# A change to a kernel

A Trainium2 kernel in Tile. Each change is traced through the code before it is run; then its result is given, and at the end why.

## The inputs

From the reference program:

~~~python
D_MODEL = 1024
BATCH = 1
SEQ = 256
DEPTH = 2
CTX_LEN = 256
GRID_W = 64
HEAD_DIM = 64
ROPE_BASE = 10000.0
EPS = 1e-6
BLOCK = 128
DIFF_HEADS = D_MODEL // (2 * HEAD_DIM)
DIFF_V_DIM = 2 * HEAD_DIM
HY_WIDTH = D_MODEL
HY_BANDS = 16
HY_EMB_DIM = 1 + 2 * HY_BANDS
HY_FF = 64
HY_FAST_DECAY = 0.3
HY_SLOW_DECAY = 1.5
HY_TARGET = 1e-2
SHORT_CONV = 3
SWA_Q_HEADS = D_MODEL // HEAD_DIM
SWA_KV_HEADS = 4
SWA_GROUP = SWA_Q_HEADS // SWA_KV_HEADS
WINDOW = 128
N_BRANCH = 3
N_EXPERTS = 16
D_EXPERT = 1024
CAPACITY_FACTOR = 2
IN_WIDTHS = (DIFF_HEADS * 2 * HEAD_DIM, DIFF_HEADS * 2 * HEAD_DIM, DIFF_HEADS * DIFF_V_DIM,
             3 * HY_WIDTH, SWA_Q_HEADS * HEAD_DIM, SWA_KV_HEADS * HEAD_DIM, SWA_KV_HEADS * HEAD_DIM,
             N_BRANCH * D_MODEL)
D_IN = sum(IN_WIDTHS)
kernel_name = "hybrid_diffattn_hyena_swa_ecmoe_dit"
_drawn_inputs = setup_inputs
def setup_inputs(seed: int = 0) -> dict:
    key = jax.random.key(seed)
    ks = jax.random.split(key, 28)
    D, L = D_MODEL, DEPTH
    def nrm(k, shape, s):
        return jax.random.normal(k, shape, jnp.float32) * s
    return {
        'x': nrm(ks[0], (BATCH, SEQ, D), 1.0),
        'c': nrm(ks[1], (BATCH, D), 1.0),
        'ctx': nrm(ks[2], (BATCH, CTX_LEN, D), 1.0),
        'c_ctx': nrm(ks[3], (D,), 1.0),
        'w_mod': nrm(ks[4], (L, D, 6 * D), 0.5 * D ** -0.5),
        'b_mod': nrm(ks[5], (L, 6 * D), 0.02),
        'norm1_g': 1.0 + nrm(ks[6], (L, D), 0.02),
        'norm2_g': 1.0 + nrm(ks[7], (L, D), 0.02),
        'w_in': nrm(ks[8], (L, D, D_IN), D ** -0.5),
        'diff_lambda': nrm(ks[9], (L, 4, HEAD_DIM), 0.1),
        'diff_subln_g': 1.0 + nrm(ks[10], (L, DIFF_V_DIM), 0.02),
        'hy_conv_w': nrm(ks[11], (L, SHORT_CONV, 3 * HY_WIDTH), SHORT_CONV ** -0.5),
        'hy_conv_b': nrm(ks[12], (L, 3 * HY_WIDTH), 0.02),
        'hy_ff_w1': nrm(ks[13], (L, HY_EMB_DIM, HY_FF), HY_EMB_DIM ** -0.5),
        'hy_ff_b1': nrm(ks[14], (L, HY_FF), 0.02),
        'hy_ff_w2': nrm(ks[15], (L, HY_FF, HY_FF), HY_FF ** -0.5),
        'hy_ff_b2': nrm(ks[16], (L, HY_FF), 0.02),
        'hy_ff_w3': nrm(ks[17], (L, HY_FF, 2 * HY_WIDTH), HY_FF ** -0.5),
        'hy_sin_freq': 1.0 + nrm(ks[18], (L, HY_FF), 0.02),
        'hy_bias': nrm(ks[19], (L, HY_WIDTH), 1.0),
        'swa_sink': nrm(ks[20], (L, SWA_Q_HEADS), 0.5),
        'w_branch': nrm(ks[21], (L, N_BRANCH, D, D), D ** -0.5),
        'w_out': nrm(ks[22], (L, D, D), D ** -0.5),
        'router_w': nrm(ks[23], (L, D, N_EXPERTS), D ** -0.5),
        'moe_w1': nrm(ks[24], (L, N_EXPERTS, D, D_EXPERT), D ** -0.5),
        'moe_w3': nrm(ks[25], (L, N_EXPERTS, D, D_EXPERT), D ** -0.5),
        'moe_w2': nrm(ks[26], (L, N_EXPERTS, D_EXPERT, D), D_EXPERT ** -0.5),
        'final_g': 1.0 + nrm(ks[27], (D,), 0.02),
    }
def setup_inputs(seed=0):
    import zlib
    import numpy as np
    out = dict(_drawn_inputs(seed))
    spreads = {}
    factors = {'norm1_g': 4.652,
     'norm2_g': 6.616,
     'diff_lambda': 6.986,
     'diff_subln_g': 64.0,
     'hy_conv_b': 4.914,
     'hy_ff_b1': 8.0,
     'hy_ff_b2': 8.0,
     'hy_sin_freq': 8.0,
     'swa_sink': 8.0,
     'final_g': 9.661}
    for name, (base, spread) in spreads.items():
        noise = np.random.default_rng([zlib.crc32(name.encode()), seed]).standard_normal(out[name].shape)
        drawn = base * np.exp(spread * noise) if base else spread * noise
        out[name] = __import__('jax').numpy.asarray(drawn.astype(out[name].dtype))
    for name, factor in factors.items():
        out[name] = (out[name] * factor).astype(out[name].dtype)
    return out
~~~

## The kernel

This version passes the check below. Parts that the changes do not touch are left out, as marked.

~~~python
import math
from collections import deque
from contextlib import ExitStack
import numpy as np
import concourse.bass as bass
import concourse.tile as tile
from concourse import mybir
from concourse._compat import with_exitstack
F32 = mybir.dt.float32
F32R = mybir.dt.float32r
BF = mybir.dt.bfloat16
I32 = mybir.dt.int32
# ... lines 13 to 15 left out
D = 1024
KT = 8
T = 256
L = 2
# ... lines 20 to 27 left out
O_DQ, O_DK, O_DV, O_HY, O_SQ, O_SK, O_SV, O_GT = 0, 1024, 2048, 3072, 6144, 7168, 7424, 7680
# ... lines 29 to 31 left out
BUFS = {"a16": 9, "a4": 8, "a2": 8, "a1": 3, "t": 24}
def constants():
    f = np.float32
    ident = np.eye(128, dtype=f)
    tok = np.arange(T)
    row = (tok // GRID_W).astype(f)
    col = (tok % GRID_W).astype(f)
    inv = np.power(f(10000.0), -np.arange(16, dtype=f) / f(16)).astype(f)
    ang = np.stack([row[:, None] * inv, col[:, None] * inv], axis=1).astype(np.float64)
    c, s = np.cos(ang), np.sin(ang)
    rc = np.stack([c, c], axis=2).reshape(T, HD).T
    rs = np.stack([-s, s], axis=2).reshape(T, HD).T
    ropec = np.concatenate([rc, rc], axis=0).astype(f)
    ropes = np.concatenate([rs, rs], axis=0).astype(f)
    iota1 = np.broadcast_to(np.arange(1, CAP + 1, dtype=f), (128, CAP))
    cst = np.concatenate([ident, ropec, ropes, iota1], axis=1)
    tri = (np.arange(128)[:, None] < np.arange(128)[None, :]).astype(f)
    q = np.arange(T)[:, None]
    k = np.arange(T)[None, :]
    msk = np.where(np.abs(k - q) <= WINDOW, 0.0, -1e30).astype(f)
    cst2 = np.concatenate([tri, msk[:128], msk[128:]], axis=1)
    t = np.arange(T, dtype=np.float64)
    w = (2.0 * np.arange(T) + 1.0) * math.pi / 512.0
    fc, fs = np.cos(t[:, None] * w[None, :]), np.sin(t[:, None] * w[None, :])
    dft = np.stack([fc, fs, fc.T / 256.0, fs.T / 256.0])
    dft = dft.reshape(4, 2, 128, 256).transpose(2, 0, 1, 3).astype(f)
    tl = np.linspace(0.0, 1.0, T, dtype=f)[:, None]
    wl = (f(2.0 * math.pi) * np.arange(T, dtype=f)[:, None] / f(T)).astype(f)
    fb = np.linspace(1e-4, 15, 16, dtype=f)[None, :]
    a = (fb * wl).astype(np.float64)
    emb = np.concatenate([tl.astype(np.float64), np.cos(a), -np.sin(a)], axis=-1).T.astype(f)
    dl = np.abs(np.linspace(math.log(1e-2) / 0.3, math.log(1e-2) / 1.5, D, dtype=f))
    dec = np.exp((-tl * dl).astype(np.float64)).astype(f)
    return {"cst": cst, "cst2": cst2, "dft": dft, "emb": emb, "dec": dec}
class Arena:
    def __init__(self):
        self.free = []
        self.owed = 0
    def grow(self, slab):
        for i in range(8):
            self.free.append((slab, i))
    def alloc(self, task=None):
        if task is not None:
            task.used += 1
            assert task.used <= task.need
            self.owed -= 1
        slab, i = self.free.pop(0)
        return Slot(self, task, slab, i)
class Slot:
    def __init__(self, arena, task, slab, i):
        self.arena, self.task, self.slab, self.i = arena, task, slab, i
        self.ap = slab[:, i, :]
    def v(self, *shape):
        n = int(np.prod(shape))
        ap = self.ap[:, 0:n]
        if len(shape) == 1:
            return ap
        names = "abcd"[:len(shape)]
        kw = {c: m for c, m in zip(names[1:], shape[1:])}
        return ap.rearrange(f"p ({' '.join(names)}) -> p {' '.join(names)}", **kw)
    def drop(self):
        self.arena.free.append((self.slab, self.i))
        if self.task is not None:
            self.task.used -= 1
            self.arena.owed += 1
# ... lines 97 to 140 stand in the diff
class Kernel:
    def __init__(self, ctx, tc, A, out, dbg=None, layers=L, stop=None):
        self.tc, self.nc, self.A, self.out, self.dbg = tc, tc.nc, A, out, dbg or {}
        self.layers, self.stop = layers, stop
        self.cnt = 0
        self.one = ctx.enter_context(tc.tile_pool(name="one", bufs=1))
        self.pool = ctx.enter_context(tc.tile_pool(name="rot", bufs=1))
        self.ps = ctx.enter_context(tc.tile_pool(name="ps", bufs=1, space=bass.MemoryType.PSUM))
# ... lines 149 to 155 stand in the diff
        self.cnt += 1
        return self.pool.tile(shape, dt, name=f"{name}_{self.cnt}", tag=tag, bufs=BUFS[tag])
    def keep(self, shape, dt=F32, name="k"):
        self.cnt += 1
        return self.one.tile(shape, dt, name=f"{name}_{self.cnt}")
    def bank(self, shape, tag="b"):
        self.cnt += 1
# ... lines 163 to 170 stand in the diff
        self.mm(out, ah, bl, False, False)
# ... lines 172 to 177 stand in the diff
    def vcopy(self, out, in_):
        self.nc.vector.tensor_copy(out, in_)
    def copy(self, out, in_):
        self.flip ^= 1
# ... lines 182 to 216 left out
    def setup(self):
# ... lines 218 to 227 left out
        xt = self.sb("a16", [128, 4, D], name="xtok")
# ... lines 229 to 232 left out
        self.modc = [self.keep([128, 6, KT, 2], name=f"mod{l}") for l in range(L)]
        self.mod_raw = {}
        for i in range(4):
            t = self.sb("a16", [128, 2, 2 * D], name="wm0")
# ... lines 237 to 241 left out
        for l in range(L):
# ... lines 243 to 245 left out
            for src in (A["b_mod"][l], A["norm1_g"][l], A["norm2_g"][l], A["hy_bias"][l], A["hy_conv_b"][l],
                        A["diff_subln_g"][l], A["final_g"]):
                v = src.rearrange("(k p) -> k p", p=128)
                n = v.shape[0]
# ... lines 250 to 252 left out
            rows.append((ra, rb, r))
# ... lines 254 to 277 left out
        self.sc = self.keep([128, KT, 32], name="sc")
        nc.vector.memset(self.sc, 0.0)
        for s in range(2):
            self.ts(self.sc[:, :, s], cT[:, s * 8:(s + 1) * 8], 0.5, None, OP.mult)
        xT = self.sb("a16", [128, KT, 512], name="xT")
# ... lines 283 to 303 left out
        for l in range(L):
# ... lines 305 to 311 left out
            self.prm.append(dict(bmod=q[:, 0:48], n1=q[:, 48:56], n2=q[:, 56:64], hyb=q[:, 64:72],
# ... lines 313 to 325 left out
        self.nlam = self.keep([128, L], name="nlam")
        self.gsub = self.keep([128, L], name="gsub")
        for l in range(L):
            li = 0.8 - 0.6 * math.exp(-0.3 * l)
# ... lines 330 to 339 stand in the diff
    def sq_add(self, pss, x, k, nt):
        sq = self.sb("a2", [128, nt * 128], name="sq")
        self.nc.scalar.activation(sq, x, AF.Square)
        for i in range(nt):
            self.mm(pss[:, i:i + 1], sq[:, i * 128:(i + 1) * 128], self.ones[:, 0:1], k == 0 and i == 0, k == KT - 1 and i == nt - 1)
    def bcast_rows(self, r, nt):
        p = self.bank([128, nt * 128])
        for i in range(nt):
            dg = self.sb("a1", [128, 128], name="dg")
            self.ts(dg, self.ident, r[:, i:i + 1], None, OP.mult)
            self.mm(p[:, i * 128:(i + 1) * 128], self.ones, dg, True, True)
        rb = self.sb("a2", [128, nt * 128], name="rb")
        self.vcopy(rb, p)
        return rb
    def mod_load(self, l, v, k):
# ... lines 355 to 374 stand in the diff
        o = self.modc[l][:, v].rearrange("p (c i) s -> p c i s", i=2)
# ... lines 376 to 382 stand in the diff
        self.stt(m, m, 1.0, g[:, :, None].to_broadcast([128, KT, 2]), OP.add, OP.mult)
    def mod_rest(self):
        for l, v in ((0, 2), (0, 3), (0, 4), (0, 5), (1, 0), (1, 1), (1, 2), (1, 3), (1, 4), (1, 5)):
            yield from self.mod_vec(l, v)
            if v in (1, 4):
                self.mod_G(l, v)
            if (l, v) == (0, 4):
                self.router_prep(0)
            if (l, v) == (1, 4):
                self.router_prep(1)
    def router_prep(self, l):
        if l == 0:
            self.gw, self.cr = {}, {}
        ns = 2 if l < L - 1 else 1
# ... lines 397 to 399 left out
        for s in range(ns):
            self.tt(gw[:, s], self.wr[:, l], self.modc[l][:, 4, :, s:s + 1].to_broadcast([128, KT, NE]), OP.mult)
            for k in range(KT):
                sh = self.sb("a1", [128, 128], name="shb")
                self.ts(sh, self.ones, self.modc[l][:, 3, k, s:s + 1], None, OP.mult)
                self.mm(p[:, s], sh, self.wr[:, l, k, :], k == 0, k == KT - 1)
        self.vcopy(cr, p)
        self.gw[l], self.cr[l] = gw, cr
    def dft_consts(self):
        t = self.sb("a16", [128, 2, 4, 2, 256], F32R, name="dfth")
# ... lines 410 to 414 left out
    def sin_layer(self, p, l, j):
# ... lines 416 to 422 left out
        c2 = float((np.array(2 * math.pi - c1, np.float32).view(np.uint32) & np.uint32(0xFFFFF000)).view(np.float32))
# ... lines 424 to 430 left out
    def filter(self, l):
        nc, A = self.nc, self.A
        emb = self.sb("a1", [33, 256], name="emb")
        nc.scalar.dma_start(emb, A["emb"])
        w12 = self.sb("a1", [64, 2, 64], name="w12")
        nc.scalar.dma_start(w12[0:33, 0], A["hy_ff_w1"][l])
# ... lines 437 to 448 stand in the diff
        def part(i):
            return fs[:, i, :].rearrange("p (a c) -> p a c", a=2)
        for hf in range(D // W):
            c0 = hf * W
            w3 = part(0)[0:64]
            nc.scalar.dma_start(w3, A["hy_ff_w3"][l].rearrange("f (d c) -> f d c", d=2)[:, :, c0:c0 + W])
            dec = part(1)
            nc.scalar.dma_start(dec, A["dec"].rearrange("(a p) c -> p a c", p=128)[:, :, c0:c0 + W])
            h = [part(2), part(3)]
            for tt in range(2):
                for d in range(2):
# ... lines 460 to 473 stand in the diff
            for j, op in enumerate((OP.add, OP.subtract)):
                hs = part(4 + j)
                if j == 0:
                    nc.vector.memset(h[1][0:1, 0, :], 0.0)
                self.tt(hs, h[0], h[1], op)
# ... lines 479 to 484 stand in the diff
                    for tt in range(2):
# ... lines 486 to 492 stand in the diff
        lo = self.sb("a16", [128, KT, nt], F32R, name="hlo")
        m = self.modc[l]
        for k in range(KT):
            x = self.sb("a2", [128, nt], name="hx")
# ... lines 497 to 515 left out
    def run_blocks(self, bl, nl, ahead=2):
        ns = 0
        for j, b in enumerate(bl):
            while ns < min(j + ahead, len(bl)):
# ... lines 520 to 522 left out
                    self.load_block(bl[nl])
                    nl += 1
            if b.pre:
                b.pre()
# ... lines 527 to 538 stand in the diff
        self.nc.vector.stream_shuffle(sh, v, mask=SWAP)
        self.tt(sh, sh, self.ropes, OP.mult, self.nc.gpsimd)
        self.tt(v, v, self.ropec, OP.mult)
        self.tt(v, v, sh, OP.add)
    def turn(self, w, task):
# ... lines 544 to 548 left out
        o = self.bg.arena.alloc(task)
# ... lines 550 to 552 left out
    def diff_task(self, l, h, q, k, vr, nq):
        return lambda task: self.diff_gen(task, l, h, q, k, vr, nq)
    def diff_gen(self, task, l, h, q, k, vr, nq):
        nc = self.nc
        ar = self.bg.arena
        p = self.bank([128, 4, 128])
        for i in range(4):
            self.tr(p[:, i], vr.ap[:, i * 128:(i + 1) * 128])
        vr.drop()
# ... lines 562 to 568 stand in the diff
            k0, n = (0, 512) if t < 2 else (256, 256)
            P, sm, nm = [], self.tiny(2), self.tiny(2)
            for m in range(2):
                p = self.bank([128, n])
                r = slice(m * 64, m * 64 + 64)
                self.mm(p, q.ap[r, t * 128:(t + 1) * 128], k.ap[r, k0:k0 + n], True, True)
                nc.vector.reduce_max(nm[:, m:m + 1], p, axis=AX.X, negate=True)
                e = ar.alloc(task)
                nc.scalar.activation(e.ap[:, 0:n], p, AF.Exp, bias=nm[:, m:m + 1], accum_out=sm[:, m:m + 1])
                P.append(e)
# ... lines 579 to 588 left out
        def pv(t, w):
            n, wt = w.n, w.v(w.n, 128)
            p = self.bank([128, 128])
            for i in range(n):
                self.mm(p, wt[:, i], vt[:, 4 - n + i], i == 0, i == n - 1)
            w.drop()
            self.vcopy(y[:, t], p)
# ... lines 596 to 634 stand in the diff
        nc = self.nc
        ar = self.bg.arena
        n = 512 if t < 2 else 256
        W = []
        for hh in range(2):
            hd = l * 16 + g * 8 + hh * 4 + m
            sk, nsk = self.sink[:, hd:hd + 1], self.nsink[:, hd:hd + 1]
            r = slice(hh * 64, hh * 64 + 64)
            qs = q.ap[r, t * 128:(t + 1) * 128]
            p = self.bank([128, n])
            if t < 2:
                self.mm(p[:, 0:256], self.identb, self.mask[:, t], True, False)
                self.mm(p[:, 0:256], qs, k[r, 0:256], False, True)
                self.mm(p[:, 256:512], qs, k[r, 256:512], True, True)
            else:
                self.mm(p, qs, k[r, 256:512], True, True)
# ... lines 651 to 653 left out
            w = ar.alloc(task)
            w.n = n // 128
            e = w.ap[:, 0:n]
            nc.scalar.activation(e, p, AF.Exp, bias=nm, accum_out=sm)
            nc.scalar.activation(es, sk, AF.Exp, bias=nm)
            self.tt(sm, sm, es, OP.add)
# ... lines 660 to 681 stand in the diff
        sl = self.bg.slot()
        u = sl.v(ns, 256)
        self.nc.scalar.activation(u, pv, AF.Identity, bias=b[:, ci:ci + 1], scale=w[:, 1, ci:ci + 1])
        self.stt(u[:, :, 1:], pv[:, :, :-1], w[:, 0, ci:ci + 1], u[:, :, 1:], OP.mult, OP.add)
        self.stt(u[:, :, :-1], pv[:, :, 1:], w[:, 2, ci:ci + 1], u[:, :, :-1], OP.mult, OP.add)
        return sl
    def hyena_task(self, l, c, u3, ns):
        return lambda task: self.hyena_gen(task, l, c, u3, ns)
    def hyena_gen(self, task, l, c, u3, ns):
        nc = self.nc
        ar = self.bg.arena
# ... lines 693 to 699 stand in the diff
                self.tr(p[:, tt, s], uv[:, s, tt * 128:(tt + 1) * 128])
        uh = self.sb("a2", [128, 2, ns * 128], F32R, name="uh")
        ul = self.sb("a2", [128, 2, ns * 128], F32R, name="ul")
# ... lines 703 to 709 stand in the diff
            p = self.bank([128, 2, ns * 128])
            for ft in range(2):
                sl = slice(ft * 128, (ft + 1) * 128)
# ... lines 713 to 719 stand in the diff
        for (ja, jb, op) in ((0, 1, OP.subtract), (1, 0, OP.add)):
            sa, sb = ar.alloc(task), ar.alloc(task)
            a, b = sa.v(2, ns, 128), sb.v(2, ns, 128)
            self.tt(a, U[0], Kb[ja], OP.mult)
            self.tt(b, U[1], Kb[jb], OP.mult)
            self.tt(a, a, b, op, nc.gpsimd)
            yh = self.sb("a2", [128, 2, ns, 128], F32R, name="yh")
            yl = self.sb("a2", [128, 2, ns, 128], F32R, name="yl")
            self.split(yh, yl, a)
# ... lines 729 to 735 stand in the diff
            for ft in range(2):
                for j in range(2):
                    yh, yl = Yc[j]
                    ch, cl = self.dft[2 + j]
                    self.mm3(p[:, s], (yh[:, ft, s], yl[:, ft, s]), (ch[:, ft], cl[:, ft]), n == 0, n == 3)
                    n += 1
        self.stt(uv, uv, self.prm[l]["hyb"][:, c:c + 1], p, OP.mult, OP.add)
# ... lines 743 to 749 stand in the diff
        nq = 4 if full else 2
        nt = nq * 128
        ns = nq // 2
        bl = []
        win = A["w_in"][l]
        st = {}
        def H():
            return self.h
        def add(srcs, hl, n, evac, pre=None):
            bl.append(Block(srcs, hl, n, evac, pre))
        def cols(w, c0, n=128):
            return [((slice(0, 128), slice(0, KT), slice(0, n)), w.rearrange("(k p) n -> p k n", p=128)[:, :, c0:c0 + n])]
        def newY(b):
            def f():
                self.Y[l, b] = self.sb("a16", [128, KT, nt], name="Y")
            return f
        def ev_q(key, n, scale):
            def f(p):
                r = self.bg.slot()
                self.acopy(r.ap[:, 0:n], p, scale=scale)
# ... lines 770 to 787 stand in the diff
                def ev_v(p, h=h):
# ... lines 789 to 802 stand in the diff
                    t = self.sb("a16", [128, 2, KT, nt], F32R, name="yb")
                    self.yb = (t[:, 0], t[:, 1])
                y = self.Y.pop((l, b))
                for k in range(KT):
                    self.split(self.yb[0][:, k], self.yb[1][:, k], y[:, k], nc.gpsimd if k % 2 else None)
            for j in range(KT):
                def ev_g(p):
                    g = self.bg.slot()
                    nc.scalar.activation(g.ap[:, 0:nt], p, AF.Tanh, scale=0.5)
                    st["g"] = g
# ... lines 813 to 818 stand in the diff
                    else:
                        self.stt(g, g, 1.0, p, OP.add, OP.mult)
                        self.tt(o, o, g, OP.add, nc.gpsimd)
                    sl.drop()
                add(cols(win, O_GT + b * D + j * 128), H, nt, ev_g, pre if j == 0 else None)
                w = A["w_branch"][l, b]
                if b < 2:
                    srcs = cols(w, j * 128)
                else:
                    v = w.rearrange("(g hh m d) n -> g hh d m n", g=2, hh=2, m=4)
                    srcs = [((slice(hh * 64, hh * 64 + 64), slice(g * 4, g * 4 + 4), slice(0, 128)),
                             v[g, hh][:, :, j * 128:(j + 1) * 128]) for g in range(2) for hh in range(2)]
                add(srcs, lambda: self.yb, nt, ev_b)
        def swa_in():
            for j in range(2):
                def ev_sv(p, j=j):
                    if j == 0:
                        self.svt = [self.sb("a2", [128, 4, 128], name="svt") for _ in range(2)]
                    vr = self.bg.slot()
# ... lines 838 to 842 left out
                    self.vcopy(self.svt[j], q)
                add(cols(win, O_SV + j * 128), H, 512, ev_sv)
            for g in range(2):
                def ev_sk(p, g=g):
# ... lines 847 to 849 left out
                    st["sk", g] = r
                add(cols(win, O_SK + g * 128), H, 512, ev_sk, newY(2) if g == 0 else None)
                for m in range(4):
                    def ev_s(p, g=g, m=m):
                        ev_q("sq", nt, 0.125)(p)
                        q = st.pop("sq")
                        for t in range(nq):
# ... lines 857 to 867 stand in the diff
                self.xT = self.sb("a16", [128, KT, 512], name="xT")
                nc.gpsimd.dma_start(self.xT, self.spill)
                self.mg = tuple(self.sb("a16", [128, KT, nt], F32R, name="mg") for _ in range(2))
            else:
                t = self.sb("a16", [128, 2, KT, nt], F32R, name="mg")
                self.mg = (t[:, 0], t[:, 1])
            for k in range(KT):
# ... lines 875 to 881 stand in the diff
                for s in range(ns):
                    sl = slice(s * 256, s * 256 + 256)
                    self.stt(self.xT[:, j, sl], p[:, sl], self.modc[l][:, 2, j, s:s + 1], self.xT[:, j, sl], OP.mult, OP.add)
                self.sq_add(self.pss, self.xT[:, j, 0:nt], j, nq)
            add(cols(A["w_out"][l], j * 128), lambda: self.mg, nt, ev_o, pre_out if j == 0 else None)
        return bl
    def moe(self, l):
        nc, A = self.nc, self.A
        nq = 4 if l < L - 1 else 2
        ns = nq // 2
        M = 32 * ns
        NC = 128 // M
        N = D // NC
        nf = N // 128
        mod = self.modc[l]
        chunks = []
        for e in range(NE):
            for n in ("moe_w1", "moe_w3", "moe_w2"):
                for hf in range(2):
                    chunks.append(A[n][l, e].rearrange("(k p) n -> p k n", p=128)[:, hf * 4:hf * 4 + 4, :])
        self.mw = []
        self.mused = 0
        def fill(room):
            while len(self.mw) < min(len(chunks), self.mused + room):
                t = self.sb("a16", [128, 4, D], name="mw")
                nc.sync.dma_start(t, chunks[len(self.mw)])
                self.mw.append(t)
        def body():
            xT = self.xT
            r = self.tiny(nq)
            self.rsqrt(r, self.pss[:, 0:nq], nq, 1.0 / D)
            p = self.bank([128, nq, NE])
            for t in range(nq):
                for k in range(KT):
                    self.mm(p[:, t], xT[:, k, t * 128:(t + 1) * 128], self.gw[l][:, t // 2, k], k == 0, k == KT - 1)
            aff = self.sb("a1", [128, 2, ns, NE], name="aff")
            for t in range(nq):
                self.stt(aff[:, t % 2, t // 2], p[:, t], r[:, t:t + 1], self.cr[l][:, t // 2], OP.mult, OP.add)
            mx = self.tiny(nq)
# ... lines 921 to 934 left out
            xr = [self.sb("a16", [128, nq, D], F32R, name="xr") for _ in range(2)] if l < L - 1 else None
            if xr is None:
                x2 = self.sb("a16", [128, 2, nq, D], F32R, name="xr")
                xr = [x2[:, 0], x2[:, 1]]
            todo = [(t, hf) for t in range(nq) for hf in range(2)]
            def xrow():
                t, hf = todo.pop(0)
# ... lines 942 to 948 left out
            for _ in range(4):
# ... lines 950 to 964 left out
            self.mm(p[:, 0], self.tri, mb16[:, 0], True, True)
            self.mm(p[:, 1], self.onesb, mb16[:, 0], True, False)
            self.mm(p[:, 1], self.tri, mb16[:, 1], False, True)
            self.stt(mt, p, 1.0, mt, OP.add, OP.mult)
            while todo:
                xrow()
            S = [self.sb("a4", [128, 2, 512], F32R, name="S") for _ in range(ns)]
# ... lines 972 to 978 left out
            def gather(g):
                xg[g] = [self.sb("a4", [128, 4, 4, M], name="xg") for _ in range(2)]
                for k2 in range(4):
                    p = self.bank([128, 2, ns, 128])
                    for kk in range(2):
                        k = k2 * 2 + kk
                        for s in range(ns):
                            for i in range(2):
                                for h in range(2):
                                    self.mm(p[:, kk, s], xr[h][:, s * 2 + i, k * 128:(k + 1) * 128],
                                            S[s][:, i, g * 128:(g + 1) * 128], i == 0 and h == 0, i == 1 and h == 1)
                    for kk in range(2):
                        k = k2 * 2 + kk
                        for s in range(ns):
                            o = xg[g][k // 4][:, k % 4, :, s * 32:s * 32 + 32]
                            v = p[:, kk, s].rearrange("p (e c) -> p e c", e=4)
                            if s == 0:
                                nc.scalar.activation(o, v, AF.Identity, bias=mod[:, 3, k, s:s + 1], scale=mod[:, 4, k, s:s + 1])
                            else:
                                self.ts(o, v, mod[:, 4, k, s:s + 1], mod[:, 3, k, s:s + 1], OP.mult, OP.add)
            def back(g):
                p = self.bank([128, nq, 128])
# ... lines 1001 to 1005 left out
                        self.tr(p[:, s * 2 + i], sg.rearrange("p e c -> p (e c)"))
                sgt[g] = self.sb("a2", [128, nq, 128], name="sgt")
                self.vcopy(sgt[g], p)
            def prod(out, st, ws):
# ... lines 1010 to 1017 stand in the diff
            def expert(e):
                g, j = divmod(e, 4)
                if j == 0:
                    yS[g] = [self.sb("a4", [128, D], name="yS") for _ in range(ns)]
                st = lambda k: xg[g][k // 4][:, k % 4, j, :]
                w = self.mw[6 * e:6 * e + 6]
                a = self.bank([128, N])
                prod(a, st, w[0:2])
                s1 = self.sb("a2", [128, N], name="s1")
                nc.scalar.activation(s1, a, AF.Silu)
                b = self.bank([128, N])
                w = self.mw[6 * e:6 * e + 6]
                prod(b, st, w[2:4])
# ... lines 1031 to 1036 left out
                y = self.bank([128, N], "d")
                w = self.mw[6 * e:6 * e + 6]
                prod(y, lambda k: aT[:, k % nf, (k // nf) * M:(k // nf + 1) * M], w[4:6])
                for c in range(NC):
                    for s in range(ns):
                        self.copy(yS[g][s][j * 32:(j + 1) * 32, c * N:(c + 1) * N], y[c * M + s * 32:c * M + s * 32 + 32, :])
            def scatter(g):
                for k in range(KT):
                    p = self.bank([128, ns, 256], "d")
                    for s in range(ns):
                        self.mm(p[:, s], yS[g][s][:, k * 128:(k + 1) * 128],
                                sgt[g][:, 2 * s:2 * s + 2].rearrange("p i t -> p (i t)"), True, True)
                        sl = slice(s * 256, s * 256 + 256)
                        self.stt(xT[:, k, sl], p[:, s], mod[:, 5, k, s:s + 1], xT[:, k, sl], OP.mult, OP.add)
                    if g == 3:
                        self.sq_add(self.pss, xT[:, k, 0:nq * 128], k, nq)
# ... lines 1053 to 1058 left out
            for e in range(NE):
# ... lines 1060 to 1063 left out
                if j == 2 and g < 3:
                    gather(g + 1)
                    back(g + 1)
                    if g == 2:
                        if l < L - 1:
                            self.dft_consts()
                            self.bg.add("filter", lambda task: self.filter(l + 1))
                        else:
# ... lines 1072 to 1078 stand in the diff
    def norm_next(self, l, nl):
        r = self.tiny(4)
        self.rsqrt(r, self.pss, 4, 1.0 / D)
        return self.bcast_rows(r, 4)
    def final(self):
# ... lines 1084 to 1089 left out
        for t in range(2):
            for hf in range(2):
# ... lines 1092 to 1095 left out
                if hf:
                    self.acopy(o, p, scale=r[:, t:t + 1])
                else:
                    self.ts(o, p, r[:, t:t + 1], None, OP.mult)
# ... lines 1100 to 1111 stand in the diff
            ev = last.evac
            def first(p, ev=ev, fill=fill):
                ev(p)
                fill(4)
            last.evac = first
# ... lines 1117 to 1130 left out
def kernel(**inputs):
# ... lines 1132 to 1135 left out
    for name, a in [(n, inputs[n]) for n in _INS] + list(constants().items()):
        a = np.ascontiguousarray(a)
        arrays[f"in_{name}_dram"] = a
        A[name] = nc.dram_tensor(f"in_{name}_dram", a.shape, mybir.dt.from_np(a.dtype), kind="ExternalInput").ap()
# ... lines 1140 to 1144 left out
~~~

## The check

Each version is built for the chip and then run in the instruction-level simulator with its race detector on. The run must end, and the outputs must be finite and agree with the reference within bounds. A version can fail by a data race, a semaphore race, a deadlock, NaN or inf, wrong values, a read of memory that it has not written, or a refusal by the build. The simulator fills memory that was never written with NaN and refuses most reads of bytes that still belong to an earlier tile. Tile gives a tile its slot at its first write; tiles of one tag take their slots in the order in which the code first writes them, while other ready work may be reordered; a deadlock over slots is found when the kernel is built.

## Change 1, to the kernel above

~~~diff
--- before.py
+++ after.py
@@ -97,44 +97,53 @@
 class Task:
     def __init__(self, group, gen, need):
         self.group, self.need, self.used = group, need, 0
+        self.ready = 0.0
         self.gen = gen(self)
 class Background:
-    def __init__(self, width=2):
+    def __init__(self, width=4, rate=0.8):
         self.wait, self.live = deque(), deque()
-        self.width = width
+        self.width, self.rate = width, rate
         self.credit = 0.0
+        self.now = 0.0
         self.arena = Arena()
     def add(self, group, gen, need=0):
         self.wait.append(Task(group, gen, need))
-    def step(self):
+    def start(self):
         ar = self.arena
         while self.wait and len(self.live) < self.width and \
                 len(ar.free) - ar.owed >= self.wait[0].need:
             t = self.wait.popleft()
             ar.owed += t.need
+            t.ready = self.now
             self.live.append(t)
-        assert self.live
-        t = self.live.popleft()
+    def step(self, t):
+        t0 = self.now
         try:
-            cost = next(t.gen)
+            t.ready = next(t.gen)
+            t.ready = self.now + t.ready
         except StopIteration:
             assert t.used == 0
-            ar.owed -= t.need
-            return 0.0
-        self.live.append(t)
-        return cost
+            self.arena.owed -= t.need
+            self.live.remove(t)
+        self.credit -= self.now - t0
+    def force(self):
+        self.start()
+        self.step(min(self.live, key=lambda t: t.ready))
     def pump(self, ns):
-        self.credit = min(self.credit + ns, 4000.0)
-        while self.credit > 0 and (self.live or self.wait):
-            self.credit -= self.step()
-        self.credit = min(self.credit, 2000.0)
+        self.credit = min(self.credit + ns * self.rate, 3000.0)
+        self.start()
+        if self.credit > 0:
+            for t in self.live:
+                if t.ready <= self.now:
+                    self.step(t)
+                    break
     def slot(self):
         while len(self.arena.free) - self.arena.owed < 1:
-            self.step()
+            self.force()
         return self.arena.alloc()
     def drain(self, group):
         while any(t.group == group for t in (*self.live, *self.wait)):
-            self.step()
+            self.force()
 class Block:
     def __init__(self, srcs, hl, n, evac, pre=None):
         self.srcs, self.hl, self.n, self.evac, self.pre = srcs, hl, n, evac, pre
@@ -149,7 +158,6 @@
         self.dram = ctx.enter_context(tc.tile_pool(name="scr", bufs=1, space=bass.MemoryType.DRAM))
         ctx.enter_context(tc.manual_schedule())
         self.bg = Background()
-        self.slow = Background(1)
         self.Y, self.K = {}, {}
         self.flip = 0
     def sb(self, tag, shape, dt=F32, name="w"):
@@ -163,8 +171,10 @@
         return self.ps.tile(shape, F32, name=f"p_{self.cnt}", tag=tag, bufs={"b": 5, "d": 2, "m": 1}[tag])
     def tiny(self, n, dt=F32):
         return self.sb("t", [128, n], dt, "t")
-    def mm(self, out, lhsT, rhs, start, stop):
-        self.nc.tensor.matmul(out, lhsT=lhsT, rhs=rhs, start=start, stop=stop)
+    def mm(self, out, lhsT, rhs, start, stop, tiles=1):
+        n = int(np.prod(out.shape[1:]))
+        self.bg.now += max(56.0, n * (1.67 if lhsT.dtype == F32 else 0.42)) / tiles
+        self.nc.tensor.matmul(out, lhsT=lhsT, rhs=rhs, start=start, stop=stop, skip_group_check=tiles > 1)
     def mm3(self, out, a, b, start, stop):
         (ah, al), (bh, bl) = a, b
         self.mm(out, ah, bh, start, False)
@@ -172,6 +182,7 @@
         self.mm(out, al, bh, False, stop)
     def tr(self, out, in_):
         n = in_.shape[0]
+        self.bg.now += 119.0
         self.nc.tensor.transpose(out, in_, self.ident[:n, :n])
     def acopy(self, out, in_, scale=1.0):
         self.nc.scalar.activation(out, in_, AF.Copy, scale=scale)
@@ -330,10 +341,9 @@
             self.stt(self.nlam[:, l:l + 1], ex[:, 2 * l + 1:2 * l + 2], -li, ex[:, 2 * l:2 * l + 1], OP.add, OP.subtract)
             self.ts(self.gsub[:, l:l + 1], self.prm[l]["subg"], 1.0 - li, None, OP.mult)
         self.dft_consts()
-        for _ in self.filter(0):
-            pass
+        self.bg.add("filter", lambda task: self.filter(0))
         for v in range(2):
-            for _ in self.mod_vec(0, v):
+            for _ in self.mod_vec(0, v, False):
                 pass
         self.mod_G(0, 1)
         return rb
@@ -355,20 +365,21 @@
         t = self.sb("a4", [128, D], name="wm")
         self.nc.sync.dma_start(t, self.A["w_mod"][l, k * 128:(k + 1) * 128, v * D:(v + 1) * D])
         self.mod_raw[l, v, k] = t
-    def mod_vec(self, l, v):
+    def mod_vec(self, l, v, pause=True):
         acc = self.bank([128, 256], "m")
         for k in range(KT):
             if (l, v, k) not in self.mod_raw:
                 self.mod_load(l, v, k)
-                yield 0.0
+                yield 4000.0
             w = self.mod_raw.pop((l, v, k))
             for c in range(4):
-                self.nc.tensor.matmul(acc[c * 32:(c + 1) * 32, :], lhsT=self.sc[:, k, :], rhs=w[:, c * 256:(c + 1) * 256],
-                                      start=k == 0, stop=k == KT - 1, skip_group_check=True)
-            yield 510.0
+                self.mm(acc[c * 32:(c + 1) * 32, :], self.sc[:, k, :], w[:, c * 256:(c + 1) * 256], k == 0, k == KT - 1, 4)
+            if pause:
+                yield 8000.0
         m = self.sb("a1", [128, 256], name="mrow")
         self.vcopy(m, acc)
-        yield 0.0
+        if pause:
+            yield 2000.0
         p = self.bank([128, 2, 4, 32])
         for i in range(2):
             self.tr(p[:, i].rearrange("p c j -> p (c j)"), m[:, i * 128:(i + 1) * 128])
@@ -376,7 +387,7 @@
         b = self.prm[l]["bmod"][:, v * 8:(v + 1) * 8].rearrange("p (c i) -> p c i", i=2)
         for i in range(2):
             self.tt(o[:, :, i, :], p[:, i, :, 0:2], b[:, :, i, None].to_broadcast([128, 4, 2]), OP.add)
-        yield 240.0
+        yield 0.0
     def mod_G(self, l, v):
         g = self.prm[l]["n1" if v == 1 else "n2"]
         m = self.modc[l][:, v]
@@ -437,12 +448,12 @@
         nc.scalar.dma_start(w12[:, 1], A["hy_ff_w2"][l])
         p = self.bank([128, 256])
         self.mm(p[0:64], w12[0:33, 0], emb, True, True)
-        yield 430.0
         z = self.sin_layer(p[0:64], l, 1)
+        yield 7000.0
         p = self.bank([128, 256])
         self.mm(p[0:64], w12[:, 1], z, True, True)
-        yield 430.0
         z = self.sin_layer(p[0:64], l, 2)
+        yield 7000.0
         K = self.sb("a16", [128, 2, 2, D], name="K")
         W = 256
         fs = self.sb("a16", [128, 8, 512], name="fs")
@@ -460,14 +471,14 @@
                     p = self.bank([128, W])
                     self.mm(p, z[:, tt * 128:(tt + 1) * 128], w3[:, d, :], True, True)
                     self.tt(h[d][:, tt, :], p, dec[:, tt, :], OP.mult)
-                yield 860.0
+                yield 3000.0
             pn = self.bank([128, W], "m")
             for i, (d, tt) in enumerate(((0, 0), (0, 1), (1, 0), (1, 1))):
                 ab = self.sb("a1", [128, W], name="ab")
                 nc.scalar.activation(ab, h[d][:, tt, :], AF.Abs)
                 self.mm(pn, self.ones, ab, i == 0, i == 3)
                 if i % 2:
-                    yield 860.0
+                    yield 2000.0
             rn = self.sb("a1", [128, W], name="rn")
             self.ts(rn, pn, EPS, None, OP.add)
             nc.vector.reciprocal(rn, rn)
@@ -479,6 +490,7 @@
                 hh = self.sb("a2", [128, 2, W], F32R, name="hh")
                 hl = self.sb("a2", [128, 2, W], F32R, name="hl")
                 self.split(hh, hl, hs)
+                yield 3000.0
                 dh, dl = self.dft[j]
                 for ft in range(2):
                     p = self.bank([128, W])
@@ -486,7 +498,7 @@
                         sl = slice(ft * 128, (ft + 1) * 128)
                         self.mm3(p, (dh[:, tt, sl], dl[:, tt, sl]), (hh[:, tt], hl[:, tt]), tt == 0, tt == 1)
                     self.tt(K[:, j, ft, c0:c0 + W], p, rn, OP.mult)
-                    yield 690.0
+                    yield 0.0
         self.K[l] = K
     def make_h(self, rb, l, nt=512):
         hi = self.sb("a16", [128, KT, nt], F32R, name="hhi")
@@ -527,12 +539,12 @@
             hi, lo = b.hl()
             p = self.bank([128, b.n], "d")
             for k in range(KT):
+                t0 = self.bg.now
                 self.mm3(p, (b.wh[:, k], b.wl[:, k]), (hi[:, k, 0:b.n], lo[:, k, 0:b.n]), k == 0, k == KT - 1)
-                if k == 3:
-                    self.bg.pump(self.rate * b.n / 512)
+                if k < KT - 1:
+                    self.bg.pump(self.bg.now - t0)
             b.evac(p)
-            self.bg.pump(self.rate * b.n / 512)
-            self.slow.pump(300.0)
+            self.bg.pump(self.bg.now - t0)
     def rope(self, raw, n=256):
         v = raw[:, 0:n]
         sh = self.sb("a1", [128, n], name="sh")
@@ -562,7 +574,7 @@
         vs = ar.alloc(task)
         vt = vs.v(4, 128)
         self.vcopy(vt, p)
-        yield 480.0
+        yield 2500.0
         y = self.sb("a2", [128, nq, 128], name="yd")
         ss = self.tiny(4)
         def scores(t):
@@ -596,39 +608,39 @@
             jk = self.sb("a1", [128, 128], name="jk")
             nc.scalar.activation(jk, y[:, t], AF.Square, accum_out=ss[:, t:t + 1])
         w0 = scores(0)
-        yield 1700.0
+        yield 2500.0
         w1 = scores(1)
-        yield 1700.0
+        yield 2500.0
         w0 = self.turn(w0, task)
-        yield 480.0
+        yield 2500.0
         w1 = self.turn(w1, task)
         pv(0, w0)
-        yield 1340.0
+        yield 2000.0
         if nq == 4:
             w0 = scores(2)
             pv(1, w1)
-            yield 1700.0
+            yield 1000.0
             w1 = scores(3)
-            yield 860.0
+            yield 4000.0
             w0 = self.turn(w0, task)
             w1 = self.turn(w1, task)
-            yield 480.0
+            yield 2500.0
             pv(2, w0)
             pv(3, w1)
         else:
             pv(1, w1)
         for z in (q, k, vs):
             z.drop()
-        yield 860.0
+        yield 2000.0
         r = self.tiny(4)
         self.rsqrt(r[:, :nq], ss[:, :nq], nq, 1.0 / 128)
         self.tt(y, y, r[:, :nq, None].to_broadcast([128, nq, 128]), OP.mult)
-        yield 0.0
+        yield 4000.0
         p = self.bank([128, nq * 128])
         for i in range(nq):
             self.tr(p[:, i * 128:(i + 1) * 128], y[:, i])
         self.acopy(self.Y[l, 0][:, h], p, scale=self.gsub[:, l:l + 1])
-        yield 120.0 * nq
+        yield 0.0
     def swa_task(self, l, g, m, q, k, t, last):
         return lambda task: self.swa_gen(task, l, g, m, q, k, t, last)
     def swa_gen(self, task, l, g, m, q, k, t, last):
@@ -660,22 +672,22 @@
             nc.vector.reciprocal(es, sm)
             self.ts(e, e, es, None, OP.mult)
             W.append(w)
-            yield 970.0 if t < 2 else 430.0
+            yield 500.0 if hh == 0 else 4000.0
         if last:
             q.drop()
         n //= 128
         for hh in range(2):
             W[hh] = self.turn(W[hh], task)
-        yield 240.0 * n
+        yield 2500.0
         p = self.bank([128, 128])
         for i in range(n):
             for hh in range(2):
-                nc.tensor.matmul(p[hh * 64:hh * 64 + 64], lhsT=self.svt[g][:, 4 - n + i, hh * 64:hh * 64 + 64],
-                                 rhs=W[hh].v(n, 128)[:, i], start=i == 0, stop=i == n - 1, skip_group_check=True)
+                self.mm(p[hh * 64:hh * 64 + 64], self.svt[g][:, 4 - n + i, hh * 64:hh * 64 + 64],
+                        W[hh].v(n, 128)[:, i], i == 0, i == n - 1, 2)
         for w in W:
             w.drop()
         self.vcopy(self.Y[l, 2][:, g * 4 + m, t * 128:(t + 1) * 128], p)
-        yield 230.0 * n
+        yield 0.0
     def conv(self, l, p, ci, ns):
         w, b = self.prm[l]["cw"], self.prm[l]["cb"]
         pv = p.rearrange("p (s t) -> p s t", s=ns)
@@ -693,7 +705,7 @@
         x0, uv, v = [z.v(ns, 256) for z in u3]
         self.tt(uv, uv, v, OP.mult, nc.gpsimd)
         u3[2].drop()
-        yield 0.0
+        yield 4000.0
         p = self.bank([128, 2, ns, 128])
         for tt in range(2):
             for s in range(ns):
@@ -703,7 +715,7 @@
         pf = p.rearrange("p a s c -> p a (s c)")
         self.acopy(uh, pf)
         self.tt(ul, pf, uh.bitcast(F32), OP.subtract)
-        yield 240.0 * ns
+        yield 2500.0
         U = []
         for j in range(2):
             dh, dl = self.dft[j]
@@ -713,7 +725,6 @@
                 for tt in range(2):
                     self.mm3(p[:, ft], (dh[:, tt, sl], dl[:, tt, sl]), (uh[:, tt], ul[:, tt]), tt == 0, tt == 1)
             U.append(p.rearrange("p f (s c) -> p f s c", s=ns))
-            yield 700.0 * ns
         K = self.K[l]
         Kb = [K[:, j, :, None, c * 128:(c + 1) * 128].to_broadcast([128, 2, ns, 128]) for j in range(2)]
         Yc = []
@@ -729,7 +740,7 @@
             sa.drop()
             sb.drop()
             Yc.append((yh, yl))
-            yield 0.0
+        yield 8000.0
         p = self.bank([128, ns, 256])
         for s in range(ns):
             n = 0
@@ -743,7 +754,7 @@
         self.tt(self.Y[l, 1][:, c].rearrange("p (s t) -> p s t", s=ns), uv, x0, OP.mult, nc.gpsimd)
         u3[0].drop()
         u3[1].drop()
-        yield 1400.0 * ns
+        yield 0.0
     def mixer(self, l):
         nc, A = self.nc, self.A
         full = l < L - 1
@@ -770,18 +781,20 @@
                 self.rope(r.ap)
                 st[key] = r
             return f
+        def pre_hy():
+            self.bg.drain("filter")
+            newY(1)()
+        def pre_diff():
+            newY(0)()
+            for _ in range(2):
+                self.bg.arena.grow(self.sb("a16", [128, 8, 512], name="arena"))
         def hyena_in():
             for c in range(KT):
-                def pre_hy():
-                    newY(1)()
-                    self.bg.arena = Arena()
-                    for _ in range(2):
-                        self.bg.arena.grow(self.sb("a16", [128, 8, 512], name="arena"))
                 for j in range(3):
                     def ev_c(p, c=c, j=j):
                         st["u", j] = self.conv(l, p, j * 8 + c, ns)
                         if j == 2:
-                            self.bg.add("hy", self.hyena_task(l, c, [st.pop(("u", i)) for i in range(3)], ns), 2)
+                            self.bg.add("hy", self.hyena_task(l, c, [st.pop(("u", i)) for i in range(3)], ns), 4)
                     add(cols(win, O_HY + j * D + c * 128), H, nt, ev_c, pre_hy if c == 0 and j == 0 else None)
         def diff_in():
             for h in range(NH):
@@ -789,14 +802,12 @@
                     vr = self.bg.slot()
                     self.acopy(vr.ap, p)
                     self.bg.add("diff", self.diff_task(l, h, st.pop("q"), st.pop("k"), vr, nq), 4)
-                add(cols(win, O_DQ + h * 128), H, nt, ev_q("q", nt, 0.125), newY(0) if h == 0 else None)
+                add(cols(win, O_DQ + h * 128), H, nt, ev_q("q", nt, 0.125), pre_diff if h == 0 else None)
                 add(cols(win, O_DK + h * 128), H, 512, ev_q("k", 512, 1.0))
                 add(cols(win, O_DV + h * 128), H, 512, ev_v)
         def branch(b, first, group):
             def pre():
                 self.bg.drain(group)
-                if first:
-                    self.merged = self.sb("a16", [128, KT, nt], name="merged")
                 if full:
                     self.yb = tuple(self.sb("a16", [128, KT, nt], F32R, name="yb") for _ in range(2))
                 else:
@@ -813,6 +824,8 @@
                 def ev_b(p, j=j):
                     sl = st.pop("g")
                     g = sl.ap[:, 0:nt]
+                    if first and j == 0:
+                        self.merged = self.sb("a16", [128, KT, nt], name="merged")
                     o = self.merged[:, j]
                     if first:
                         self.stt(o, g, 1.0, p, OP.add, OP.mult)
@@ -857,11 +870,11 @@
                             self.bg.add("swa", self.swa_task(l, g, m, q, st["sk", g], t, t == nq - 1), 2)
                     add([((slice(0, 128), slice(0, KT), slice(hh * 64, hh * 64 + 64)),
                           cols(win, O_SQ + (g * 8 + hh * 4 + m) * 64, 64)[0][1]) for hh in range(2)], H, nt, ev_s)
+        diff_in()
         hyena_in()
-        diff_in()
-        branch(1, True, "hy")
         swa_in()
-        branch(0, False, "diff")
+        branch(0, True, "diff")
+        branch(1, False, "hy")
         branch(2, False, "swa")
         def pre_out():
             if full:
@@ -875,7 +888,9 @@
                 hi, lo, m = self.mg[0][:, k], self.mg[1][:, k], self.merged[:, k]
                 self.acopy(hi, m, scale=0.5)
                 self.stt(lo, m, 0.5, hi.bitcast(F32), OP.mult, OP.subtract)
-            self.slow.drain("mod")
+            self.bg.drain("mod")
+            assert not self.bg.live and not self.bg.wait
+            self.bg.arena = Arena()
             self.pss = self.bank([128, 4], "m")
         for j in range(KT):
             def ev_o(p, j=j):
@@ -1010,8 +1025,7 @@
                 for k in range(KT):
                     w = ws[k // 4]
                     for c in range(NC):
-                        nc.tensor.matmul(out[c * M:(c + 1) * M, :], lhsT=st(k), rhs=w[:, k % 4, c * N:(c + 1) * N],
-                                         start=k == 0, stop=k == KT - 1, skip_group_check=True)
+                        self.mm(out[c * M:(c + 1) * M, :], st(k), w[:, k % 4, c * N:(c + 1) * N], k == 0, k == KT - 1, NC)
                     if k % 4 == 3:
                         self.mused += 1
                         fill(room)
@@ -1072,7 +1086,8 @@
                             room = 7
                 if j == 3:
                     scatter(g)
-                self.bg.pump(6000.0)
+                for _ in range(3):
+                    self.bg.pump(2000.0)
                 if e == NE - 2:
                     self.bg.drain("filter")
         return fill, body
@@ -1100,12 +1115,11 @@
                 nc.sync.dma_start(self.out[0, t * 128:(t + 1) * 128, hf * 512:(hf + 1) * 512], o)
     def run(self):
         self.mod_raw = {}
-        self.rate = 1300.0
         bl = self.mixer(0)
         rb = self.setup()
         nl = self.prefetch(bl)
         self.make_h(rb, 0)
-        self.slow.add("mod", lambda task: self.mod_rest())
+        self.bg.add("mod", lambda task: self.mod_rest())
         for l in range(L):
             fill, body = self.moe(l)
             last = bl[-KT]
~~~

### Trace

1. The diff, in order.
   - `Task`/`Background`: one queue with width 4, a modelled clock `now`, and a per-task `ready` time. `pump` runs at most one step, the first ready task in `live` order.
   - `self.slow` is removed. `mm` and `tr` advance `bg.now`.
   - Setup: `filter(0)` becomes a background task. `mod_vec(0, v, False)` runs inline.
   - `mod_vec`: yields become delays (4000, 8000, 2000). It touches PSUM tag "m" and tags a4, a1.
   - `filter`: new delays. It touches PSUM tags "b" and "m", and a1, a2, a16.
   - `run_blocks`: a pump after every k.
   - `diff_gen`, `swa_gen`, `hyena_gen`: yields moved, and hyena need goes 2→4.
   - `mixer`: order is diff, hyena, swa, branches 0, 1, 2. The arena grows in `pre_diff`, `drain("filter")` moves into `pre_hy`, and `merged` is first allocated in `ev_b`.
   - `pre_out`: drains "mod" on `bg`, then makes a new arena.
   - MoE: `prod` goes through `mm`; three pumps of 2000.
   - `run`: "mod" is added to `bg`.

2. Clock and list handling. In `pump`, `step` may call `self.live.remove(t)` inside `for t in self.live`, but `break` follows at once, so the iterator is never advanced after the mutation. In `step`, `t.ready = next(t.gen)` then `t.ready = self.now + t.ready` uses the clock after the step's matmuls. `mm` uses `self.bg`, which is created in `__init__` before any matmul is emitted. Nothing wrong here.

3. `mm(..., tiles)` keeps the old operands. In `mod_vec` the positional arguments are out, lhsT, rhs, `k == 0`, `k == KT - 1`, 4, which gives `skip_group_check=True` as before. The `prod` and PV calls pass NC and 2. With ns = 1, NC = 4; with ns = 2, NC = 2; both exceed 1. Flags and shapes are unchanged.

4. Hyena need. The task calls `vs`-like slots only through `sa, sb = ar.alloc(task), ar.alloc(task)`. Both are dropped within a pass, so peak use is 2 against need 4. The moved yields put both transforms' U banks and both spectra in one step: two "b" banks of 5, and four a2 tiles (yh, yl twice) on top of uh and ul, that is 6 of 8. Other tasks share a2, so the pool is tighter, but uh and ul have had their last read by the time yh is written. The count alone gives no cycle.

5. Who now runs together? Before the change, `filter(0)` was exhausted in setup by `for _ in self.filter(0): pass`, and `mod_rest` ran later on `self.slow`. `filter(1)` ran in the MoE, after `self.slow.drain("mod")` in `pre_out`. So the two generators never overlapped. Now setup does `self.bg.add("filter", ...)` and `run` does `self.bg.add("mod", ...)`, both with need 0. At the first `start()`, `len(ar.free) - ar.owed >= 0` holds and width is 4, so `live` becomes [filter, mod]. The first block's `pre` is `pre_diff`, which drains nothing; `drain("filter")` waits for `pre_hy`, 24 blocks later.

6. What do they share? `bufs={"b": 5, "d": 2, "m": 1}[tag]`: tag "m" has one bank. `mod_vec` does `acc = self.bank([128, 256], "m")`, writes it from k = 0 to k = 7 with `yield 8000.0` after each k, and reads it only in `self.vcopy(m, acc)`. `filter` does `pn = self.bank([128, W], "m")`, writes it in four matmuls with yields, and reads it in `self.ts(rn, pn, EPS, ...)`. The question is whether pn's first write falls between acc's first and last access.

7. Timeline with numbers. A mixer k costs three f32r matmuls of 512 columns: 3 × 512 × 0.42 = 645. Credit gained is 645 × 0.8 = 516 per pump.
   - First pump: filter runs its first matmul (256 × 1.67 = 428), credit is 88, ready at about +7000.
   - Second pump: filter is not ready, so mod steps. If `(0, 2, 0)` is not yet loaded, it loads and returns at +4000. Otherwise it writes acc at once. Either way acc's k = 0 write is emitted before about 6000.
   - Seven delays of 8000 must then pass before k = 7, and one more before `vcopy`. So acc's read cannot be emitted by pumping before about 64000 after k = 0.
   - Filter: second layer at about 7000, the hf loop near 14000, two `yield 3000.0` steps, then pn near 20000. Filter is first in `live`, so it wins whenever ready and credit is positive.
   - 24 diff blocks of 8 × 645 = 5160 give about 124000 of main-stream clock, plus background time, so pn at about 20000 is reached inside `diff_in`.
   At that point acc has had roughly its k = 0 and 1 writes.

8. Could forcing change that order? `slot()` may call `force`, which takes the smallest `ready`. That picks the filter's 3000-type deadlines earlier than mod's 8000 ones. It cannot push mod through its eight matmul steps ahead of the filter's five, because each such mod step sets ready 8000 later. The overlap stands.

9. Consequence in code order. The tensor stream has acc k = 0.., then pn i = 0, 1, then acc k = 2.., and acc's reader later still. pn needs the only "m" slot, and that slot is released after acc's last accessor. With `tc.manual_schedule()` keeping written order, the PE waits at pn while the matmuls that would finish acc stand behind it. This is a cycle.

10. Might reordering of ready work rescue it by running acc's k = 2..7 ahead of pn? Then acc still needs `m = self.sb("a1", [128, 256], name="mrow")` to be written by `vcopy`. Tiles of tag a1 get first writes in code order. The filter's `rn = self.sb("a1", [128, W], name="rn")` comes near 24000, before mrow at over 60000. rn's first write reads pn, pn waits for acc's release, acc's release waits for mrow's copy, and mrow waits behind rn in tag a1. That cycle closes too, so neither scheduling reading escapes.

11. Remaining places, briefly. The a16 tag has 9 slots. With branch 0 first, dfth, K, hhi, hlo, Y0, Y1, Y2 and two arenas make 9. The two `yb` tiles need dfth and K released, meaning the hyena tasks finished before `drain("diff")` returns. Whether FIFO progress through `swa_in` gets there depends on pacing and stays open; it would be another slot cycle of the same kind. `merged` moved to `ev_b` is first written after the Y reads have been emitted, so it follows Y0's release. For layer 1, "mod" is drained in `pre_out` and `filter` before the last expert, so tag "m" has no such overlap there.

12. Weighing. The single "m" bank is claimed by pn while acc is half accumulated, in layer 0 and on every schedule considered. No printed line drains "filter" before "mod" starts, or the reverse. The forecast is a slot deadlock found at build, ahead of the possible a16 one.

Verdict before the run: it deadlocks (chance of passing: 6 in 100).

### Result

The version deadlocked.

~~~text
DeadlockException: Deadlock detected!
Tile p_150_685 (needed by I-688, InstMatmult from kernel.py::177) is waiting for a slot of tag 'm' of pool 'ps' (bufs=1); all of that tag's slots are held by p_114_504.
If the tiles on a line above must be live at the same time, raise bufs= for their tag or give some of them another tag.
  line 1155, in kernel: with tile.TileContext(nc) as tc:
~~~

## Trying a fix

Steps 5, 6 and 9 found it: likely p_150_685 is `pn`, first written by I-688, and p_114_504 is the half-summed `acc`, holding tag 'm' (bufs=1). The repair keeps the generators apart: `mod_rest` is queued after `drain("filter")`. That also keeps `mrow` off the filter's a1 tiles.

~~~diff
--- before.py
+++ after.py
@@ -784,4 +784,6 @@
         def pre_hy():
             self.bg.drain("filter")
+            if l == 0:
+                self.bg.add("mod", lambda task: self.mod_rest())
             newY(1)()
         def pre_diff():
@@ -1120,5 +1122,4 @@
         nl = self.prefetch(bl)
         self.make_h(rb, 0)
-        self.bg.add("mod", lambda task: self.mod_rest())
         for l in range(L):
             fill, body = self.moe(l)
~~~

In layer 0 every access of each `pn` of `filter(0)` is emitted before `mod_rest` can write an `acc`, and "mod" is drained before `self.pss` takes tag "m". The risks left are other slots: a16 reaches nine before the `yb` pair, which needs the hyena tasks finished, and two hyena tasks paused at 8000 hold all eight a2 tiles. Arena limits and twelve swa blocks make both unlikely, though left-out lines keep some doubt. Chance of passing: 66 in 100.

The patched version passed the check.

The run confirms that keeping `acc` and `pn` apart removes the build's deadlock; the patched version was not run on a chip. The patch cures the fault but adds more order than needed: `mod_rest` waits for `pre_hy` even if `filter(0)` ended earlier, so its overlap with the diff blocks is given up. The a1 benefit named in the cause is not proven.

## Why change 1 failed

Two tiles that are live together cannot share a tag with one slot. The rule comes from the message and from `bufs={"b": 5, "d": 2, "m": 1}[tag]`.

Before the change, `for _ in self.filter(0): pass` finished before "mod" started, and `self.slow.drain("mod")` came before `filter(1)`, so these two users of tag "m" never overlapped.

On a chip. The build stops while the instructions are being ordered, so no program exists and nothing reaches a chip.

The trace in hindsight. Steps 5 to 7 decided it, and their numbers recount: 3 × 512 × 0.42 is 645, the credit is 516, and 7000 + 7000 + 3000 + 3000 puts `pn` near 20000, against eight delays of 8000 before the copy of `acc`.

Two wordings of step 1 are false. `drain("filter")` does not move into `pre_hy`: the diff adds a call there, and the drain in the MoE stays. In `diff_gen` and `swa_gen` the yields do not move either: only their values change. The step's list for `mod_vec` also leaves out PSUM tag "b", which its transposes use. The verdict rests on none of these.

Step 9 rests on a guess from the name `tc.manual_schedule()`. Step 10 makes the case without it, through tag a1, where `rn` is written before `mrow`. Step 7 leaves open which pieces of w_mod are preloaded, which does not alter the overlap.

The doubt in step 11 about the nine a16 slots is settled for the patched version: it has the same a16 tiles and builds.

To carry over. When generators that used to run one after another are put into one interleaved queue, list each tag with a single slot and check whether a tile of it stays live across a yield in one of them while another may write a tile of that tag, even one that the other finishes with inside a single step.
